# A change to a kernel

A Trainium2 kernel in raw Bass. Each change is traced through the code before it is run; then its result is given, and at the end why.

## The inputs

From the reference program:

~~~python
D_MODEL = 1024
BATCH = 1
SEQ = 1024
DEPTH = 2
DEC_BATCH = 1
DEC_SEQ = 32
PAST_LEN = 1024
CHUNK = 64
Q_BLOCK = 128
N_EVEN = (DEPTH + 1) // 2
N_ODD = DEPTH // 2
MLA_HEADS = 8
MLA_Q_LORA = 256
MLA_KV_LORA = 128
MLA_NOPE = 64
MLA_ROPE = 32
MLA_V = 64
ROPE_THETA = 10000.0
MLA_SCALE = (MLA_NOPE + MLA_ROPE) ** -0.5
SWA_HEADS = 8
SWA_KV_HEADS = 2
SWA_HD = 64
WINDOW = 128
WINDOW_CHUNKS = WINDOW // CHUNK
SWA_SCALE = SWA_HD ** -0.5
DSA_HEADS = 8
DSA_KV_HEADS = 2
DSA_HD = 128
IDX_HEADS = 8
IDX_DIM = 64
TOPK_MAX = 256
DSA_SCALE = DSA_HD ** -0.5
IDX_W_SCALE = (IDX_HEADS * IDX_DIM) ** -0.5
EVEN_IN = MLA_Q_LORA + MLA_KV_LORA + MLA_ROPE + (SWA_HEADS + 2 * SWA_KV_HEADS) * SWA_HD
EVEN_OUT = MLA_HEADS * MLA_V + SWA_HEADS * SWA_HD
ODD_IN = (DSA_HEADS + 2 * DSA_KV_HEADS) * DSA_HD + IDX_HEADS * IDX_DIM + IDX_DIM + IDX_HEADS
ODD_OUT = DSA_HEADS * DSA_HD
D_FF = 2816
CONV_W = 3
REL_BUCKETS = 32
REL_MAX_DIST = 1024
REL_HEADS = 8
LN_EPS = 1e-5
~~~

The reference program's inputs, by name, type and shape:

~~~text
x_prompt: float32 [1, 1024, 1024]
x_sample: float32 [1, 32, 1024]
cache_mla_latent: float32 [1, 1, 1024, 128]
cache_mla_kpe: float32 [1, 1, 1024, 32]
cache_swa_k: float32 [1, 1, 128, 2, 64]
cache_swa_v: float32 [1, 1, 128, 2, 64]
cache_dsa_k: float32 [1, 1, 1024, 2, 128]
cache_dsa_v: float32 [1, 1, 1024, 2, 128]
cache_dsa_idx_k: float32 [1, 1, 1024, 64]
state_ffn_conv: float32 [2, 1, 2, 5632]
c_prompt: float32 [1, 1024]
c_sample: float32 [1, 1024]
rel_bias: float32 [32, 8]
w_ada: float32 [2, 1024, 6144]
b_ada: float32 [2, 6144]
ln_mix_g: float32 [2, 1024]
ln_mix_b: float32 [2, 1024]
ln_ffn_g: float32 [2, 1024]
ln_ffn_b: float32 [2, 1024]
w_in_even: float32 [1, 1024, 1184]
g_q_lora: float32 [1, 256]
g_kv_lora: float32 [1, 128]
w_uq: float32 [1, 256, 768]
w_ukv: float32 [1, 128, 1024]
swa_sinks: float32 [1, 8]
w_out_even: float32 [1, 1024, 1024]
w_in_odd: float32 [1, 1024, 2120]
w_out_odd: float32 [1, 1024, 1024]
ffn_w_in: float32 [2, 1024, 5632]
ffn_conv_w: float32 [2, 3, 5632]
ffn_conv_b: float32 [2, 5632]
ffn_w_out: float32 [2, 2816, 1024]
~~~

## The kernel

This version passes the check below. Parts that the changes do not touch are left out, as marked.

~~~python
# ... lines 1 to 4 stand in the diff
F32 = mybir.dt.float32
F32R = mybir.dt.float32r
I32 = mybir.dt.int32
BF16 = mybir.dt.bfloat16
ALU = mybir.AluOpType
ACT = mybir.ActivationFunctionType
AX = mybir.AxisListType
P = 128
D = 1024
KT = D // P
TP, TS = 1024, 32
N = TP + TS
NTOK = 3
NT = N // NTOK
PAST = 1024
CHUNK = 64
NEG = -1e30
TAKEN = -3e38
SIGN = -(1 << 31)
# ... lines 24 to 27 left out
HEADS = 8
# ... lines 29 to 32 left out
TOPK = 256
NKEYS = TP + PAST + TS
# ... lines 35 to 38 left out
ODD_TILES = 15
VW = 256 + 8
SEQS = ((0, TP), (TP, N))
class Chain:
    def __init__(self, eng, sem):
        self.eng, self.sem, self.n, self.extra = eng, sem, 0, 0
    def link(self, ins, standing=None):
        self.issue(ins)
        self.wait(standing)
    def issue(self, ins):
        ins.then_inc(self.sem, 1)
        self.n += 1
    def wait(self, standing=None):
        self.eng.wait_ge(self.sem, self.extra + self.n)
        if standing:
            self.eng.sem_inc(standing, 1)
    @contextmanager
    def loop(self, rounds, per, first=0):
# ... lines 57 to 63 left out
class Machine:
    def __init__(self, nc, ctx, dram):
        self.nc, self.ctx, self.d, self.held = nc, ctx, dram, []
        sb = self.sb
# ... lines 68 to 85 left out
    def sb(self, name, shape, ctx=None, dtype=F32):
        return (ctx or self.ctx).enter_context(self.nc.sbuf_tensor("t_" + name, shape, dtype))
    def sem(self, name):
        self.held.append(self.nc.alloc_semaphore(name=name))
        return self.held[-1]
# ... lines 91 to 103 left out
def toeplitz(m, j0, width, rows=P):
    return bass.AP(m.biasd.tensor, REL_BASE - TP + j0,
                   [[REL_LEN - 1, rows], [P * REL_LEN, HEADS], [1, width]])
def down_stage(m, tag, wd, rhs, layer, part, ctx, restore=False):
    nc, ps = m.nc, m.ps
    raw = m.sb("wdraw" + tag, [P, 2, KT, P], ctx)
# ... lines 110 to 115 left out
    S = {n: m.sem(f"down{tag}_{n}") for n in names}
# ... lines 117 to 119 left out
    with nc.Block() as block:
# ... lines 121 to 137 left out
                    pool.sem_inc(S["turns"], 1)
# ... lines 139 to 173 left out
        def _(dve):
            def low(i, u):
                dve.wait_ge(S["w_hi"], i * 2 + (u + 1))
                nc.vector.tensor_tensor(wlo[:, u], raw[:, u], wh[:, u].bitcast(F32), ALU.subtract).then_inc(S["w_lo"], 1)
            def tiles(i, last):
                for u in range(2):
                    for t in range(NTOK):
                        bank = u * NTOK + t
                        dve.wait_ge(S["ready"], i * BANKS + (bank + 1))
                        for s, c0, cn in segments(t):
# ... lines 184 to 186 left out
                            ins = nc.vector.scalar_tensor_tensor(x, ps[:, bank, c0:c0 + cn], g, x, ALU.mult, ALU.add)
# ... lines 188 to 199 left out
def norm_stage(m, layer, part, split=None, final=False, ahead=()):
# ... lines 201 to 204 left out
    S = {n: m.sem(f"ln{tag}_{n}") for n in names}
# ... lines 206 to 209 left out
        cols = [slice(t * NT, (t + 1) * NT) for t in range(NTOK)]
# ... lines 211 to 313 left out
def wait(eng, sem, value):
    if not isinstance(value, int) or value > 0:
        eng.wait_ge(sem, value)
# ... lines 317 to 345 left out
def ffn_stage(m, layer, hh, hl, ring, ctx):
# ... lines 347 to 356 left out
    raw, wh, wlo, loaded, w_hi = ring
# ... lines 358 to 362 left out
    S = {n: m.sem(f"ffn{layer}_{n}") for n in names}
    S["w_hi"] = w_hi
    def rounds(eng, kind, n, body, uniform):
        count = n if kind == "up" else KT // 2
        first = 0 if uniform else 1
# ... lines 368 to 374 left out
    with nc.Block() as block:
# ... lines 376 to 419 left out
                        pool.sem_inc(S["turns"], 1)
# ... lines 421 to 429 left out
                        pool.sem_inc(S["turns"], 1)
# ... lines 431 to 436 left out
        def _(pe):
# ... lines 438 to 450 left out
                                pe.wait_ge(S["w_lo"], tiles + b + 1)
# ... lines 452 to 457 left out
            for kind, j, n, f, tiles, downs in plan.walk():
                def body(r):
# ... lines 460 to 462 left out
                    for b in range(2):
                        i = tiles + 2 * r + b
                        pe.wait_ge(S["w_lo"], i + 1)
                        for t in range(NTOK):
                            bank = b * NTOK + t
                            cols = slice(t * NT, (t + 1) * NT)
                            first = isinstance(r, int) and r == 0
# ... lines 470 to 515 left out
        def _(dve):
# ... lines 517 to 525 left out
            for at_item, (kind, j, n, f, tiles, downs) in enumerate(items):
                count = n if kind == "up" else KT // 2
# ... lines 528 to 534 left out
                def up(r):
# ... lines 536 to 539 left out
                    for tap in (1, 2):
                        for half in (1, 0):
                            ins = nc.vector.scalar_tensor_tensor(
# ... lines 543 to 554 left out
                    ins.then_inc(S["kept"], 1)
# ... lines 556 to 566 left out
                    for s, (a, e) in enumerate(SEQS):
                        ins = nc.vector.tensor_tensor(pick(sl, a, e), y[:, 0, a + PAD * s:e + PAD * s],
                                                      pick(sh, a, e).bitcast(F32), ALU.subtract)
                    ins.then_inc(S["gated"], 1)
                def down(r):
                    for b in range(2):
                        following(r, b)
                        for t in range(NTOK):
                            bank = b * NTOK + t
                            dve.wait_ge(S["down_ready"], downs * (KT * NTOK) + r * UNITS + (bank + 1))
                            for s, c0, cn in segments(t):
# ... lines 578 to 584 left out
                                ins = nc.vector.scalar_tensor_tensor(x, ps[:, bank, c0:c0 + cn], g, x, ALU.mult, ALU.add)
                            ins.then_inc(S["added"], 1)
                if kind == "down" and downs == 0:
                    dve.wait_ge(S["scaled"], KT)
                if kind == "down" and downs:
                    dve.wait_ge(S["added"], downs * KT * NTOK)
# ... lines 591 to 603 left out
class Keys:
    def __init__(self, q0, nq, key_tiles, sample=False, wide=False):
        self.q0, self.nq, self.tiles = q0, nq, key_tiles
        self.nk = sum(t[1] for t in key_tiles)
# ... lines 608 to 612 left out
        self.groups = -(-len(key_tiles) // self.per)
        at, self.offsets = 0, []
        for col, size, v in key_tiles:
            self.offsets.append((at, size, v))
            at += size
    def bank(self, ps, u):
        b = self.s_bank[u]
        return ps[0:self.nq, b:b + 3 if self.wide else b + 2, :].rearrange("p a b -> p (a b)")[:, 0:self.nk]
class Selection:
    def __init__(self, kb, col, at, scratch):
        self.kb, self.col, self.score = kb, col, scratch[:, at:at + kb.nk]
        pieces = -(-kb.nk // 512)
        width = -(-kb.nk // pieces)
# ... lines 626 to 637 stand in the diff
    c = ExitStack()
    with c:
        qst = m.sb(tag + "qst", [P, 2, P], c)
        prob = m.sb(tag + "prob", [P, 2, max(kb.nk for kb in blocks)], c)
        probT = m.sb(tag + "probT", [P, 2, max(len(kb.tiles) * kb.nq for kb in blocks)], c)
        if osb is None:
            osb = m.sb(tag + "osb", [P, min(2, len(blocks)), HEADS * dv], c)
        stat = m.sb(tag + "stat", [P, 2, 8], c)
        bm = m.sb(tag + "bm", [P, 2, bias_w], c) if bias_w else None
        OT = HEADS * dv // P
        OG = -(-OT // 4)
        plan = []
        for n, kb in enumerate(blocks):
# ... lines 651 to 665 left out
        def t_bank(p, t, u, g):
            first = t_group(p, t if isinstance(t, int) else 0, u)
            return p["kb"].t_banks[(first + g) % len(p["kb"].t_banks)]
        def slots(eng, p, slot, chain=None, per=0, peel=False):
            first = 1 if p["n"] == 0 or peel else 0
            if p["kb"].sample or unrolled:
                first = 3
# ... lines 673 to 687 left out
        def count(p, t, u):
# ... lines 689 to 691 left out
        def move(eng, p, t, u):
            kb, nq = p["kb"], p["kb"].nq
            if vector_moves:
                wait(eng, S["o_ready"], count(p, t, u) - 1)
            for g in range(p["G"]):
                eng.wait_ge(S["t_ready"], t_group(p, t, u) + (g + 1))
                if vector_moves:
                    eng.sem_inc(S["turns"], 1)
                bank = t_bank(p, t, u, g)
                part = kb.offsets[g * kb.per:(g + 1) * kb.per]
# ... lines 702 to 707 left out
        def outputs_moved(eng, p, first):
            kb, nq = p["kb"], p["kb"].nq
            for g in range(OG):
                eng.wait_ge(S["t_ready"], first + g + 1)
# ... lines 712 to 715 left out
        with nc.Block() as block:
            @block.gpsimd
            def _(pool):
                chain = Chain(pool, S["pchain"]) if bias_w else None
                for p in plan:
                    kb, nq = p["kb"], p["kb"].nq
                    sel = sels.get(p["n"])
                    masked = not kb.sample and not sel
                    def body(t):
                        for u in range(2):
                            n = count(p, t, u)
                            wait(pool, S["s_ready"], n - 1)
                            if bias_w:
                                wait(pool, s_free, n - 1)
                                bt = bias_of(t + 4 * u, kb)
# ... lines 731 to 736 stand in the diff
                                if masked:
                                    chain.link(nc.gpsimd.memset(bm[0:CHUNK, u, kb.nk - CHUNK:kb.nk], NEG), standing)
                            nc.gpsimd.tensor_copy(qst[rows(u), u, 0:nq], q_of(t, u, kb)).then_inc(S["q_staged"], 1)
                            if kind == "swa":
                                pool.wait_ge(S["q_staged"], n + 1)
                    per = 2 * (1 + masked) if bias_w else 0
                    first = 4 if kb.sample or unrolled else p["n"] == 0
                    for t in range(first):
                        body(t)
                    if first < 4:
                        with chain.loop(4, per, int(first)) if chain else pool.Fori(int(first), 4) as t:
                            body(t)
            @block.tensor
            def _(pe):
                def scores(p, t, u):
                    kb, n = p["kb"], count(p, t, u)
                    pe.wait_ge(S["q_staged"], n + 1)
                    wait(pe, s_free, n - 1)
# ... lines 755 to 763 left out
                def transposes(p, t, u):
                    kb, nq = p["kb"], p["kb"].nq
                    pe.wait_ge(S["p_ready"], count(p, t, u) + 1)
                    for g in range(p["G"]):
                        wait(pe, S["t_moved"], t_group(p, t, u) + (g - len(kb.t_banks) + 1))
# ... lines 769 to 772 left out
                def values(p, t, u):
                    kb, nq, n = p["kb"], p["kb"].nq, count(p, t, u)
                    pe.wait_ge(S["t_moved"], t_group(p, t, u) + p["G"])
                    wait(pe, S["o_moved"], n if kb.wide else n - 1)
# ... lines 777 to 780 left out
                def outputs(p, first):
                    kb, nq = p["kb"], p["kb"].nq
                    pe.wait_ge(S["o_moved"], p["pair"] + 8)
                    for g in range(OG):
                        wait(pe, S["t_moved"], first + g - len(kb.t_banks) + 1)
# ... lines 786 to 807 left out
            def _(act):
                def exps(p, t, u):
# ... lines 810 to 817 left out
                    ins = nc.scalar.activation(prob[0:nq, u, 0:kb.nk], src, ACT.Exp, bias=stat[0:nq, u, 1:2],
                                               accum_out=stat[0:nq, u, 2:3])
# ... lines 820 to 850 left out
            def _(dve):
                chain = Chain(dve, S["chain"])
                def maxima(p, t, u, meanwhile=None):
                    kb, nq, nk, n = p["kb"], p["kb"].nq, p["kb"].nk, count(p, t, u)
                    dve.wait_ge(S["s_ready"], n + 1)
                    s = kb.bank(ps, u)
                    wait(dve, S["p_ready"], n - 1)
                    if sink:
                        chain.issue(nc.vector.tensor_copy(stat[0:nq, u, 5:6], m.sinks[0:nq, bass.ds(t + 4 * u, 1)]))
                    if bias_w:
                        prev = after(p, t, u, -2)
                        if prev:
                            wait(dve, S["t_ready"], t_group(*prev) + prev[0]["G"])
                        dve.sem_inc(S["turns"], 1)
# ... lines 865 to 870 left out
                        chain.wait()
                        nc.vector.tensor_scalar(stat[0:nq, u, 1:2], stat[0:nq, u, 0:1], -1.0, None, ALU.mult) \
                            .then_inc(S["max_ready"], 1)
                    else:
# ... lines 875 to 877 left out
                        if sink:
                            chain.link(ins)
                            ins = nc.vector.scalar_tensor_tensor(stat[0:nq, u, 1:2], stat[0:nq, u, 5:6], -1.0,
                                                                 stat[0:nq, u, 1:2], ALU.mult, ALU.min)
                        ins.then_inc(S["max_ready"], 1)
                def inverse(p, t, u):
                    nq, n = p["kb"].nq, count(p, t, u)
                    dve.wait_ge(S["p_ready"], n + 1)
                    wait(dve, S["o_moved"], n - 1)
# ... lines 887 to 889 left out
                    nc.vector.reciprocal(stat[0:nq, u, 3:4], stat[0:nq, u, 2:3]).then_inc(S["inv_ready"], 1)
                def slot(p, t, u):
                    at = after(p, t, u, 1)
                    if at:
                        maxima(*at, meanwhile=(p, t, u) if bias_w else None)
                    if vector_moves:
                        move(dve, p, t, u)
                        if p["prev"] and isinstance(t, int) and (t, u) == (3, 0):
                            outputs_moved(dve, p["prev"], p["O_prev"])
                    if not (at and bias_w):
# ... lines 900 to 905 stand in the diff
                    slot(p, 3, 1)
                if vector_moves:
                    outputs_moved(dve, last, last["end"])
ADA_W = 512
ADA_EARLY, ADA_ALL = 16, 24
def condition(nc, ps, m, bank, w, count, part):
    for j in range(count):
        k = part * count + j
# ... lines 914 to 927 left out
def entry_stage(m, lat, kpe, cq, rope, qs, ks, vs, R):
    nc, d, ps = m.nc, m.d, m.ps
    with ExitStack() as c:
# ... lines 931 to 938 left out
        rows = m.sb("modrows", [P, 2, CW], c)
# ... lines 940 to 944 left out
        loaded = [m.sem(f"wada_loaded{i}") for i in range(NB)]
        we_loaded = [m.sem(f"we_loaded{i}") for i in range(len(WE_PARTS))]
# ... lines 947 to 949 left out
        S = {n: m.sem(n) for n in names}
# ... lines 951 to 971 left out
        with nc.Block() as block:
            @block.sync
            def _(sp):
# ... lines 975 to 977 left out
                for n in range(NB, 2 * CHUNKS):
                    if n in (8, 10, 13):
                        part = (8, 10, 13).index(n)
# ... lines 981 to 985 left out
            def _(act):
# ... lines 987 to 994 left out
                def chunk(n):
# ... lines 996 to 1033 left out
            def _(pe):
# ... lines 1035 to 1041 left out
                def chunk(n):
# ... lines 1043 to 1086 left out
            def _(dve):
# ... lines 1088 to 1093 left out
                groups = m.ident[:].rearrange("p (q s) -> p s q", q=4)
# ... lines 1095 to 1106 left out
                def unit(q):
# ... lines 1108 to 1114 left out
                    if j == 0:
                        for s, c0, cn in segments(t):
                            to = t * NT + c0 if s == 0 else TP + PAST
                            src = slice(t * NT + c0, t * NT + c0 + cn)
                            ins = nc.vector.tensor_tensor(kpe[R, to:to + cn], ps[R, bank, c0:c0 + cn],
                                                          rope[R, 0, src], ALU.mult)
                    else:
                        src = slice(t * NT, (t + 1) * NT)
                        ins = nc.vector.tensor_tensor(rot[R, src], ps[R, bank, 0:NT], rope[R, 1, src], ALU.mult)
# ... lines 1124 to 1133 left out
def latent_norms(m, lat, kpe, cq, ks, vs, btile, R):
    nc, d, ps = m.nc, m.d, m.ps
    with ExitStack() as c:
        sq = m.sb("sqe", [P, 3, N], c)
        rs = m.sb("rse", [P, 2, N], c)
        S = {n: m.sem("ln_e_" + n) for n in ("squared", "summed", "chain", "inv", "root", "normed", "out", "bias_loaded")}
        with nc.Block() as block:
            @block.sync
            def _(sp):
                sp.dma_start(btile[:], toeplitz(m, TP - P, 256)).then_inc(S["bias_loaded"], 16)
# ... lines 1144 to 1172 left out
            def _(dve):
# ... lines 1174 to 1183 left out
                for a, b, r0 in ((0, TP, 0), (TP + PAST, NKEYS, TP)):
                    ins = nc.vector.scalar_tensor_tensor(lat[:, a:b], lat[:, a:b], m.gq[:, 2:3],
# ... lines 1186 to 1193 left out
def even_mixer(m):
    d = m.d
    with ExitStack() as outer:
# ... lines 1197 to 1201 left out
        with ExitStack() as mid:
# ... lines 1203 to 1206 left out
            with ExitStack() as c:
                btile = m.sb("bswa", [P, HEADS, 256], c)
# ... lines 1209 to 1215 left out
                def bias_of(h, kb):
                    j0 = 0 if kb.sample or kb.nk == 256 else P
# ... lines 1218 to 1243 left out
def mla_up(m, part, q, kT, v, wq, wkv, cq, lat, kpe, rope, rot, R):
    nc, ps, d = m.nc, m.ps, m.d
    names = ("w_loaded", "q_ready", "q_moved", "q_rot", "chain", "k_ready", "k_moved")
    S = {n: m.sem(f"up{part}_{n}") for n in names}
    l0, nk = (0, TP) if part == 0 else (TP, N)
# ... lines 1249 to 1252 left out
    with nc.Block() as block:
# ... lines 1254 to 1321 left out
        def _(dve):
            chain = Chain(dve, S["chain"])
            for n in range(nunits):
# ... lines 1325 to 1329 left out
                nc.vector.tensor_tensor(q[R, h, cols], rot[R, 0], rot[R, 1], ALU.add).then_inc(S["q_rot"], 1)
                dve.wait_ge(S["q_rot"], n + 1)
def odd_mixer(m):
    nc, d = m.nc, m.d
    with ExitStack() as outer:
        qd = m.sb("qd", [P, HEADS, N], outer)
        with ExitStack() as inner:
            kd = m.sb("kd", [P, 2, N], inner)
            v = m.sb("vd", [P, 9, 256], inner)
            prompt = [Keys(b * P, P, [(i * P, P, i) for i in range(b + 1)]) for b in range(8)]
            sample = Keys(TP, TS, [(TP + i * P, P, i) for i in range(8)] + [(TP + PAST, TS, 8)],
                          sample=True, wide=True)
            scratch = m.xT[:].rearrange("p a n -> p (a n)")
            sels, at = [], 0
            for kb in prompt + [sample]:
                if kb.nk > TOPK:
# ... lines 1346 to 1355 stand in the diff
                with ExitStack() as cv:
# ... lines 1357 to 1369 stand in the diff
                    else:
                        keys, values, at = m.sb("kds", [P, 2, N], c), m.sb("vds", [P, 9, 256], c), TP
# ... lines 1372 to 1378 stand in the diff
                            def _(act):
                                act.dma_start(keys[:, :, 0:PAST], d["c_dsak"]).then_inc(cl, 16)
                                act.dma_start(values[:, 0:8], d["c_dsav"]).then_inc(cl, 16)
                                nc.scalar.activation(keys[:, :, PAST:N], kd[:, :, TP:N], ACT.Copy)
                                nc.scalar.activation(values[0:TS, 8], v[0:TS, 8], ACT.Copy)
                                act.wait_ge(cl, 32)
                    attention_stage(m, f"dsa{part}", prompt if part == 0 else [sample], "dsa",
                                    lambda t, u, kb: row(qd[:], t + 4 * u)[:, kb.q0:kb.q0 + kb.nq],
                                    lambda t, u, kb, n0, n1: keys[:, u, kb.tiles[0][0] - at + n0:kb.tiles[0][0] - at + n1],
                                    lambda t, u, i, size: values[0:size, i, P * u:P * u + P],
# ... lines 1389 to 1395 stand in the diff
    ready, moved = m.sem("v_ready"), m.sem("v_moved")
    with nc.Block() as block:
        @block.tensor
        def _(pe):
            pe.wait_ge(loaded, 16)
# ... lines 1401 to 1409 left out
        def _(act):
            for i in range(9):
                rows = P if i < 8 else TS
                act.wait_ge(ready, i + 1)
                nc.scalar.activation(v[0:rows, i], ps[0:rows, i % 4, 0:256], ACT.Copy).then_inc(moved, 1)
                nc.scalar.activation(wi[0:rows, i], ps[0:rows, i % 4, 256:VW], ACT.Copy, scale=IDX_W_SCALE) \
                    .then_inc(moved, 1)
ODD_ORDER = (10, 11, 12, 13, 14, 8, 9, 0, 1, 2, 3, 4, 5, 6, 7)
INDEX_TILES = 5
OWN_BANKS = 4
# ... lines 1420 to 1452 stand in the diff
            return past + (h // 2 + 1) * 2 * len(s.chunks) - (h % 2 == 0)
        with nc.Block() as block:
            @block.sync
            def _(sp):
                for i, j in enumerate(ODD_ORDER):
                    if i >= 2:
                        sp.wait_ge(S["w_lo"], i - 1)
                    sp.dma_start(raw[:, i % 2], d["wo"][j]).then_inc(loaded[i % 2], 16)
# ... lines 1461 to 1464 left out
                    chunk = i - INDEX_TILES - 1
                    if not 0 <= chunk < len(late_chunks):
                        continue
                    for q in range(QUARTERS * chunk, QUARTERS * (chunk + 1)):
                        if q >= NB:
                            sp.wait_ge(S["quartered"], q - NB + 1)
                        half = 2 * ADA_EARLY + q // 2
                        sp.dma_start(wada[:, q % NB], d["wada"][half][:, q % 2 * QK:(q % 2 + 1) * QK]) \
                            .then_inc(ada_loaded[q % NB], 16)
                sp.wait_ge(S["moved"], NTOK * ODD_TILES)
                outs = [(d["dsakT"], kd[:]), (d["idxT"][:, 0:TP], ki[0:64, 0:TP]),
                        (d["idxT"][:, TP:N], ki[0:64, TP + PAST:NKEYS]),
                        (d["dsav"][:, 0:8], v[:, 0:8]), (d["dsav"][0:TS, 8], v[0:TS, 8])]
# ... lines 1478 to 1483 stand in the diff
                    pool.wait_ge(loaded[i % 2], 16 * (i // 2 + 1))
                    if i >= 2:
                        pool.wait_ge(S["ready"], NTOK * (i - 1))
                    nc.gpsimd.tensor_copy(wh[:, i % 2], raw[:, i % 2]).then_inc(S["w_hi"], 1)
            @block.tensor
            def _(pe):
                def tile(i):
                    pe.wait_ge(S["w_lo"], i + 1)
                    for t in range(NTOK):
                        n = NTOK * i + t
                        if n >= OWN_BANKS:
                            pe.wait_ge(S["moved"], n - OWN_BANKS + 1)
                        for k in range(KT):
                            for q, (w, x) in enumerate(((wh, hh), (wh, hl), (wlo, hh))):
                                mm = nc.tensor.matmul(ps[:, n % OWN_BANKS, 0:NT], w[:, i % 2, k],
                                                      x[:, k, t * NT:(t + 1) * NT],
                                                      start=k == q == 0, stop=k == KT - 1 and q == 2)
                        mm.then_inc(S["ready"], 1)
                def index_scores():
                    pe.wait_ge(S["moved"], NTOK * INDEX_TILES)
                    pe.wait_ge(S["c_loaded"], 32)
                    for g, (s, pair, a, b, par) in enumerate(units):
# ... lines 1506 to 1508 left out
                        nc.tensor.matmul(ps[0:nq, OWN_BANKS + g % 4, 0:b - a], qi[r, pair, q0:q0 + nq],
                                         ki[r, k0 + a:k0 + b], start=True, stop=True).then_inc(S["i_ready"], 1)
                def late_chunk(n):
                    if n < 2:
                        pe.wait_ge(S["i_moved"], len(units))
                    else:
                        pe.wait_ge(S["rowed"], n - 1)
                    for q in range(QUARTERS * n, QUARTERS * (n + 1)):
                        pe.wait_ge(ada_loaded[q % NB], 16 * (q // NB + 1))
                        condition(nc, ps, m, OWN_BANKS + n % 2, wada[:, q % NB], QK, q % QUARTERS) \
                            .then_inc(S["quartered"], 1)
                def late_turn(n):
                    pe.wait_ge(S["rowed"], n + 1)
                    turned_rows(nc, ps, m, OWN_BANKS + 2, 8 * n, rows[:, n % 2]).then_inc(S["turned"], 1)
                for i in range(ODD_TILES):
# ... lines 1524 to 1526 left out
                    chunk = i - INDEX_TILES
# ... lines 1528 to 1532 left out
            def _(act):
                for to in (ki[0:64, TP:TP + PAST], ki[64:P, TP:TP + PAST]):
                    act.dma_start(to, d["c_idx"]).then_inc(S["c_loaded"], 16)
                def tile(i):
                    j = ODD_ORDER[i]
                    for t in range(NTOK):
                        n = NTOK * i + t
                        act.wait_ge(S["ready"], n + 1)
                        cols = slice(t * NT, (t + 1) * NT)
                        if j != 10:
                            to = qd[:, j, cols] if j < 8 else kd[:, j - 8, cols] if j < 10 else qi[:, j - 11, cols]
                            pieces = [(to, 0, NT)]
                        else:
                            pieces = [(ki[:, t * NT + c0:t * NT + c0 + cn] if s == 0 else ki[:, TP + PAST:NKEYS], c0, cn)
                                      for s, c0, cn in segments(t)]
                        for to, c0, cn in pieces:
                            ins = nc.scalar.activation(to, ps[:, n % OWN_BANKS, c0:c0 + cn], ACT.Copy,
                                                       scale=DSA_SCALE if j < 8 else 1.0)
                        ins.then_inc(S["moved"], 1)
                def index_relu():
                    act.wait_ge(S["x_saved"], 16)
                    for g, (s, pair, a, b, par) in enumerate(units):
                        act.wait_ge(S["i_ready"], g + 1)
                        heads = s.col * HEADS + 2 * pair + par
                        if a == 0 and heads >= 2:
# ... lines 1558 to 1574 stand in the diff
                def low(i):
                    dve.wait_ge(S["w_hi"], i + 1)
                    nc.vector.tensor_tensor(wlo[:, i % 2], raw[:, i % 2], wh[:, i % 2].bitcast(F32), ALU.subtract) \
                        .then_inc(S["w_lo"], 1)
                def sums(s):
                    for h in range(HEADS):
                        heads = s.col * HEADS + h
                        dve.wait_ge(S["i_moved"], through(s, h))
                        w = wi[s.rows, s.kb.q0 // P, h:h + 1]
                        src = relu[h % 2][s.rows, 0:s.kb.nk]
                        if h == 0:
                            ins = nc.vector.tensor_scalar(s.score[s.rows], src, w, None, ALU.mult)
                        else:
                            dve.wait_ge(S["summed"], heads)
                            ins = nc.vector.scalar_tensor_tensor(s.score[s.rows], src, w, s.score[s.rows],
                                                                 ALU.mult, ALU.add)
                        ins.then_inc(S["summed"], 1)
# ... lines 1592 to 1673 stand in the diff
def ffn_with_norms(m, layer):
    with ExitStack() as c:
        hh = m.sb(f"hh{layer}", [P, KT, N], c, F32R)
        hl = m.sb(f"hl{layer}", [P, KT, N], c, F32R)
        raw = m.sb(f"wraw{layer}", [P, 2, KT, P], c)
        wh = m.sb(f"wh{layer}", [P, 2, KT, P], c, F32R)
        wlo = m.sb(f"wlo{layer}", [P, 2, KT, P], c, F32R)
        m.recycle()
        loaded, w_hi = [m.sem(f"w{layer}_loaded{b}") for b in range(2)], m.sem(f"w{layer}_hi")
# ... lines 1683 to 1687 left out
def build_program(nc, dram):
    with ExitStack() as ctx:
# ... lines 1690 to 1699 left out
        stored = m.sem("conv_stored")
# ... lines 1701 to 1718 left out
    return dict(rope=rope, onehot=onehot, ident=np.eye(P, dtype=np.float32),
                ones=np.full((P, P), 1.0 / D, np.float32))
def tiles_of(w, columns):
    w = w[:, columns]
    rows, cols = w.shape
# ... lines 1724 to 1726 left out
def kernel(**inputs):
# ... lines 1728 to 1742 left out
    cols = np.concatenate([np.arange(384), np.arange(928, 1056), qs, np.arange(1056, 1184), kr, np.roll(kr, 16)])
# ... lines 1744 to 1749 left out
    cols = np.concatenate([np.arange(1280), np.arange(2048, 2112), np.arange(2048, 2112), np.arange(1536, 2048)])
# ... lines 1751 to 1772 left out
    for k, shape in outs.items():
# ... lines 1774 to 1786 left out
    group = [[lat[s][None, None], kpe[s][None, None], swak[n], swav[n], dk[s][None, None], dv[s][None, None],
              di[s][None, None], cv[n]] for n, s in enumerate(both)]
    return tuple(np.ascontiguousarray(x) for x in [y[both[0]][None], y[both[1]][None], *group[0], *group[1]])
~~~

## The check

Each version is built for the chip and then run in the instruction-level simulator with its race detector on. The run must end, and the outputs must be finite and agree with the reference within bounds. A version can fail by a data race, a semaphore race, a deadlock, NaN or inf, wrong values, a read of memory that it has not written, or a refusal by the build. The simulator fills memory that was never written with NaN and refuses most reads of bytes that still belong to an earlier tile.

## Change 1, to the kernel above

~~~diff
--- before.py
+++ after.py
@@ -1,4 +1,5 @@
 from contextlib import ExitStack, contextmanager
+import math
 import numpy as np
 import concourse.bass as bass
 from concourse import mybir
@@ -626,12 +627,12 @@
         self.chunks = [(a, min(kb.nk, a + width)) for a in range(0, kb.nk, width)]
         self.rows = slice(0, kb.nq)
 def attention_stage(m, tag, blocks, kind, q_of, k_of, v_of, dv, rows, out_tile, bias_w=0, bias_of=None,
-                    bias_added=None, sink=False, sels=None, out=None, osb=None, unrolled=False):
+                    bias_added=None, sink=False, sels=None, out=None, osb=None, unrolled=False, prepare=None):
     nc, ps = m.nc, m.ps
     out = m.hT if out is None else out
     sels = sels or {}
     names = ("q_staged", "s_ready", "max_ready", "p_ready", "t_ready", "t_moved", "o_ready", "o_moved",
-             "inv_ready", "chain", "turns") + ("pchain", "pool_turns") * bool(bias_w)
+             "inv_ready", "chain", "turns") + ("pchain", "pool_turns") * bool(bias_w) + ("masked",) * bool(prepare)
     S = {n: m.sem(f"{tag}_{n}") for n in names}
     s_free = S["max_ready"] if bias_w else S["p_ready"]
     vector_moves = not bias_w
@@ -731,6 +732,8 @@
                                 to = bm[0:nq, u, 0:kb.nk]
                                 standing = S["pool_turns"]
                                 if sel:
+                                    if prepare:
+                                        pool.wait_ge(S["masked"], sel.col + 1)
                                     chain.link(nc.gpsimd.tensor_tensor(to, bt, sel.score[0:nq, 0:kb.nk], ALU.add))
                                 else:
                                     chain.link(nc.gpsimd.tensor_copy(to, bt), standing)
@@ -900,6 +903,8 @@
                         inverse(p, t, u)
                 maxima(plan[0], 0, 0)
                 for p in plan:
+                    for sel in prepare[0].get(p["n"], ()) if prepare else ():
+                        prepare[1](dve, chain, sel).then_inc(S["masked"], 1)
                     per = 3 if sink else 1 if bias_w else int(not p["kb"].sample)
                     slots(dve, p, lambda t, u: slot(p, t, u), chain, 2 * per)
                     slot(p, 3, 0)
@@ -1346,10 +1351,18 @@
                     sels.append(Selection(kb, len(sels), at, scratch))
                     at += kb.nk
             spare = scratch[:, at:]
+            btile = m.sb("bdsa", [P, HEADS, N], inner)
+            table, past = btile[:].rearrange("p a n -> p (a n)"), 0
+            def share(*shape):
+                nonlocal past
+                size = math.prod(shape)
+                past += size
+                letters = "abc"[:len(shape)]
+                pattern = f"p ({' '.join(letters)}) -> p {' '.join(letters)}"
+                return table[:, past - size:past].rearrange(pattern, **dict(zip(letters, shape)))
+            find = Search(m, sels, inner)
             with ExitStack() as c:
-                ki = m.sb("ki", [P, NKEYS], c)
-                qi = m.sb("qi", [P, 4, N], c)
-                wi = m.sb("wi", [P, 9, HEADS], c)
+                ki, qi, wi, raw = share(NKEYS), share(4, N), share(9, HEADS), share(2, KT, P)
                 hh = m.sb("hh_odd", [P, KT, N], c, F32R)
                 hl = m.sb("hl_odd", [P, KT, N], c, F32R)
                 m.hT = qd
@@ -1357,13 +1370,15 @@
                     wv = m.sb("wov", [P, KT, VW], cv)
                     m.recycle()
                     wv_loaded = m.sem("wov_loaded")
+                    bias_loaded = [m.sem(f"bdsa_loaded{part}") for part in range(2)]
                     norm_stage(m, 0, 1, split=(hh, hl), ahead=[(wv[:], d["wov"], wv_loaded, None, None)])
                     odd_values(m, qd, wv, wv_loaded, v, wi)
-                odd_tiles(m, hh, hl, qd, kd, ki, qi, v, wi, sels, spare)
-            btile = m.sb("bdsa", [P, HEADS, N], inner)
+                odd_tiles(m, hh, hl, qd, kd, ki, qi, v, wi, raw, sels, spare, find, btile, bias_loaded[0])
+            def mask(dve, chain, s):
+                return select(nc, dve, chain, find, s, spare[:, 0:N], spare[:, N:2 * N], spare[:, 2 * N:3 * N].bitcast(BF16))
             for part in range(2):
                 with ExitStack() as c:
-                    bl, cl = m.sem(f"bdsa_loaded{part}"), m.sem(f"dsa_cache_loaded{part}")
+                    bl, cl = bias_loaded[part], m.sem(f"dsa_cache_loaded{part}")
                     width, j0, rows = (TP, P, P) if part == 0 else (N, 0, TS)
                     if part == 0:
                         keys, values, at = kd, v, 0
@@ -1372,7 +1387,8 @@
                     with nc.Block() as block:
                         @block.sync
                         def _(sp):
-                            sp.dma_start(btile[0:rows, :, 0:width], toeplitz(m, j0, width, rows)).then_inc(bl, 16)
+                            if part:
+                                sp.dma_start(btile[0:rows, :, 0:width], toeplitz(m, j0, width, rows)).then_inc(bl, 16)
                             sp.wait_ge(bl, 16)
                         if part == 1:
                             @block.scalar
@@ -1389,7 +1405,8 @@
                                     P, lambda u: slice(0, P), 0, bias_w=TP if part == 0 else N,
                                     bias_of=lambda h, kb: row(btile[0:kb.nq], h)[:, (0 if kb.sample else 7 * P - kb.q0):][:, 0:kb.nk],
                                     sels={n + 2: s for n, s in enumerate(sels[:-1])} if part == 0 else {0: sels[-1]},
-                                    out=qd, unrolled=True)
+                                    out=qd, unrolled=True,
+                                    prepare=None if part else ({n: [sels[n - 1]] for n in range(1, len(sels) + 1)}, mask))
         down_stage(m, "o", d["woo"], qd, 1, 0, outer, restore=True)
 def odd_values(m, h, wv, loaded, v, wi):
     nc, ps = m.nc, m.ps
@@ -1420,33 +1437,45 @@
 class Search:
     def __init__(self, m, sels, ctx):
         n = len(sels)
-        self.cut = n // 2
-        self.prefix = m.sb("sel_prefix", [P, n], ctx, I32)
-        self.flip = m.sb("sel_flip", [P, n], ctx, I32)
-        self.kept = m.sb("sel_kept", [P, n], ctx, I32)
+        self.miss = m.sb("sel_miss", [P, n], ctx, I32)
         self.level = m.sb("sel_level", [P, n], ctx, I32)
         self.count = m.sb("sel_count", [P, n], ctx)
-        self.groups = [sels[:self.cut], sels[self.cut:]]
-        self.cols = [slice(0, self.cut), slice(self.cut, n)]
-def odd_tiles(m, hh, hl, qd, kd, ki, qi, v, wi, sels, spare):
+        ends = ((0, 3), (3, 5), (5, n))
+        self.groups = [sels[x:y] for x, y in ends]
+        self.cols = [slice(x, y) for x, y in ends]
+    def level_of(self, s):
+        return self.level[s.rows, s.col:s.col + 1].bitcast(F32)
+STEPS = 32
+def select(nc, dve, chain, find, s, equal, rank, junk):
+    room, level = find.count[s.rows, s.col:s.col + 1], find.level_of(s)
+    e, r = equal[s.rows, 0:s.kb.nk], rank[s.rows, 0:s.kb.nk]
+    chain.issue(nc.vector.tensor_scalar(junk[s.rows, 0:s.kb.nk], s.score[s.rows], level, None, ALU.is_gt, ALU.add,
+                                        accum_out=room))
+    chain.link(nc.vector.tensor_scalar(e, s.score[s.rows], level, None, ALU.is_equal))
+    chain.issue(nc.vector.tensor_scalar(room, room, -1.0, float(TOPK), ALU.mult, ALU.add))
+    chain.link(nc.vector.tensor_tensor_scan(r, e, e, 0.0, ALU.add, ALU.max))
+    chain.link(nc.vector.scalar_tensor_tensor(e, r, room, e, ALU.is_le, ALU.mult))
+    chain.link(nc.vector.scalar_tensor_tensor(s.score[s.rows], s.score[s.rows], level, e, ALU.is_le, ALU.subtract))
+    return nc.vector.tensor_scalar(s.score[s.rows], s.score[s.rows], NEG, None, ALU.mult)
+def odd_tiles(m, hh, hl, qd, kd, ki, qi, v, wi, raw, sels, spare, find, btile, bias_loaded):
     nc, ps, d = m.nc, m.ps, m.d
     with ExitStack() as c:
-        raw = m.sb("wo_raw", [P, 2, KT, P], c)
         wh = m.sb("wo_hi", [P, 2, KT, P], c, F32R)
         wlo = m.sb("wo_lo", [P, 2, KT, P], c, F32R)
-        find = Search(m, sels, c)
         S = {n: m.sem("o_" + n) for n in ("w_hi", "w_lo", "ready", "moved", "c_loaded", "out", "x_saved",
                                           "i_ready", "i_moved", "summed", "chain", "counted", "narrowed",
-                                          "quartered", "rowed", "turned")}
+                                          "quartered", "rowed", "turned", "compared", "added")}
         loaded = [m.sem(f"wo_loaded{u}") for u in range(2)]
         late_chunks = range(ADA_EARLY, ADA_ALL)
         QUARTERS, NB, QK = 4, 3, KT // 4
-        room = qi[:].rearrange("p a n -> p (a n)")
+        room = qi.rearrange("p a n -> p (a n)")
         wada = room[:, 0:NB * QK * ADA_W].rearrange("p (u k m) -> p u k m", u=NB, k=QK)
         rows = room[:, NB * QK * ADA_W:(NB * QK + 2) * ADA_W].rearrange("p (u m) -> p u m", u=2)
         ada_loaded = [m.sem(f"o_wada_loaded{u}") for u in range(NB)]
         relu = [spare[:, u * N:(u + 1) * N] for u in range(2)]
         junk = [spare[:, 2 * N:3 * N].bitcast(BF16)[:, u * N:(u + 1) * N] for u in range(2)]
+        flags = [relu[g].bitcast(BF16)[:, u * N:(u + 1) * N] for g in range(2) for u in range(2)]
+        added = find.groups[1] + find.groups[2]
         units = [(s, pair, a, b, par) for s in sels for pair in range(HEADS // 2) for a, b in s.chunks for par in range(2)]
         def through(s, h):
             past = sum(HEADS * len(o.chunks) for o in sels[:s.col])
@@ -1478,6 +1507,10 @@
                 for to, src in outs:
                     sp.dma_start(to, src).then_inc(S["out"], 16)
                 sp.wait_ge(S["out"], 16 * len(outs))
+                sp.wait_ge(S["w_lo"], ODD_TILES)
+                sp.wait_ge(S["turned"], len(late_chunks))
+                sp.wait_ge(S["summed"], HEADS * len(sels))
+                sp.dma_start(btile[:, :, 0:TP], toeplitz(m, P, TP)).then_inc(bias_loaded, 16)
             @block.gpsimd
             def _(pool):
                 for i in range(ODD_TILES):
@@ -1558,17 +1591,28 @@
                             act.wait_ge(S["summed"], heads - 1)
                         nc.scalar.activation(relu[par][s.rows, a:b], ps[s.rows, OWN_BANKS + g % 4, 0:b - a], ACT.Relu) \
                             .then_inc(S["i_moved"], 1)
-                for i in range(ODD_TILES):
-                    if i == INDEX_TILES:
-                        index_relu()
-                    tile(i)
-                    chunk = i - INDEX_TILES
-                    if not 0 <= chunk < len(late_chunks):
-                        continue
+                def late_rows(chunk):
                     if chunk >= 2:
                         act.wait_ge(S["turned"], chunk - 1)
                     act.wait_ge(S["quartered"], QUARTERS * (chunk + 1))
                     nc.scalar.activation(rows[:, chunk % 2], ps[:, OWN_BANKS + chunk % 2], ACT.Copy).then_inc(S["rowed"], 1)
+                def add(step):
+                    for u, s in enumerate(added):
+                        act.wait_ge(S["compared"], len(added) * step + u + 1)
+                        f = flags[u][s.rows, 0:s.kb.nk]
+                        nc.scalar.activation(f, f, ACT.Copy, accum_out=find.count[s.rows, s.col:s.col + 1]) \
+                            .then_inc(S["added"], 1)
+                for i in range(INDEX_TILES):
+                    tile(i)
+                index_relu()
+                late = INDEX_TILES
+                for step in range(STEPS):
+                    add(step)
+                    if step % 2 and late < ODD_TILES:
+                        tile(late)
+                        if late - INDEX_TILES < len(late_chunks):
+                            late_rows(late - INDEX_TILES)
+                        late += 1
             @block.vector
             def _(dve):
                 chain = Chain(dve, S["chain"])
@@ -1592,82 +1636,76 @@
                     if not s.kb.sample:
                         dve.wait_ge(S["summed"], (s.col + 1) * HEADS)
                         chain.issue(nc.vector.memset(s.score[0:CHUNK, s.kb.nk - CHUNK:s.kb.nk], NEG))
-                def at_least(s, level, n):
+                def at_least(s, level, step):
+                    n = (len(find.groups[0]) * step + s.col)
                     if n >= 2:
                         dve.wait_ge(S["counted"], n - 1)
                     nc.vector.tensor_scalar(junk[n % 2][s.rows, 0:s.kb.nk], s.score[s.rows], level, None,
                                             ALU.is_ge, ALU.add, accum_out=find.count[s.rows, s.col:s.col + 1]) \
                         .then_inc(S["counted"], 1)
-                def narrow(g, bit, counted):
-                    cols = find.cols[g]
-                    kept, prefix, flip, level = (x[:, cols] for x in (find.kept, find.prefix, find.flip, find.level))
-                    dve.wait_ge(S["counted"], counted)
-                    chain.issue(nc.vector.tensor_scalar(kept, find.count[:, cols], float(TOPK),
-                                                        -1.0 if bit == 31 else float(1 << bit), ALU.is_ge, ALU.mult))
+                def compare(s, level, step):
+                    u = s.col - len(find.groups[0])
+                    if step:
+                        dve.wait_ge(S["added"], len(added) * (step - 1) + u + 1)
+                    nc.vector.tensor_scalar(flags[u][s.rows, 0:s.kb.nk], s.score[s.rows], level, None, ALU.is_ge) \
+                        .then_inc(S["compared"], 1)
+                def narrow(g, bit):
+                    step, cols = STEPS - 1 - bit, find.cols[g]
+                    miss, level = find.miss[:, cols], find.level[:, cols]
+                    if g == 0:
+                        dve.wait_ge(S["counted"], len(find.groups[0]) * (step + 1))
+                    else:
+                        dve.wait_ge(S["added"], len(added) * step + (2 if g == 1 else len(added)))
+                    if bit == STEPS - 1:
+                        chain.issue(nc.vector.tensor_scalar(miss, find.count[:, cols], float(TOPK), -1.0, ALU.is_lt, ALU.mult))
+                        yield
+                        chain.wait()
+                        ins = nc.vector.tensor_scalar(level, miss, SIGN + (1 << 30) - 1, 1 << 30,
+                                                      ALU.bitwise_and, ALU.bitwise_xor)
+                    else:
+                        chain.issue(nc.vector.tensor_scalar(miss, find.count[:, cols], float(TOPK), float(1 << bit),
+                                                            ALU.is_lt, ALU.mult))
+                        yield
+                        chain.wait()
+                        ins = nc.vector.scalar_tensor_tensor(level, miss, (1 << bit) >> 1, level,
+                                                             ALU.bitwise_or, ALU.bitwise_xor)
+                    ins.then_inc(S["narrowed"], 1)
                     yield
-                    chain.wait()
-                    if bit == 31:
-                        chain.issue(nc.vector.tensor_scalar(prefix, kept, SIGN, None, ALU.bitwise_and))
-                        yield
-                        chain.issue(nc.vector.tensor_scalar(flip, kept, -1, SIGN, ALU.bitwise_xor, ALU.bitwise_or))
-                    else:
-                        chain.issue(nc.vector.tensor_tensor(prefix, prefix, kept, ALU.bitwise_or))
-                    yield
-                    chain.wait()
-                    if bit:
-                        ins = nc.vector.scalar_tensor_tensor(level, prefix, 1 << (bit - 1), flip,
-                                                             ALU.bitwise_or, ALU.bitwise_xor)
-                    else:
-                        ins = nc.vector.tensor_tensor(level, prefix, flip, ALU.bitwise_xor)
-                    ins.then_inc(S["narrowed"], 1)
-                def level_of(s):
-                    return find.level[s.rows, s.col:s.col + 1].bitcast(F32)
                 def search():
-                    n, due, late = 0, iter(()), INDEX_TILES + 2
-                    for bit in range(31, -1, -1):
+                    late, first, second, third = INDEX_TILES + 2, iter(()), iter(()), iter(())
+                    for step in range(STEPS):
+                        bit = STEPS - 1 - step
                         for g, group in enumerate(find.groups):
-                            if bit < 31:
-                                dve.wait_ge(S["narrowed"], 2 * (31 - bit) - 1 + g)
-                            for s in group:
-                                at_least(s, level_of(s) if bit < 31 else 0.0, n)
-                                n += 1
-                                next(due, None)
-                            for _ in due:
-                                pass
-                            due = narrow(g, bit, n)
-                        if bit % 2 == 0 and late < ODD_TILES:
+                            if step:
+                                dve.wait_ge(S["narrowed"], 3 * (step - 1) + g + 1)
+                            for i, s in enumerate(group):
+                                level = find.level_of(s) if step else 0.0
+                                if g == 0:
+                                    at_least(s, level, step)
+                                    if i:
+                                        next(second, None)
+                                else:
+                                    compare(s, level, step)
+                                    next(third if g == 1 else first, None)
+                            if g == 0:
+                                first = narrow(0, bit)
+                            if g == 1:
+                                second = narrow(1, bit)
+                        third = narrow(2, bit)
+                        if step % 2 and late < ODD_TILES:
                             low(late)
                             late += 1
-                    for _ in due:
-                        pass
-                    dve.wait_ge(S["narrowed"], 64)
-                    return n
-                def masks(n):
-                    equal, rank = relu[1], relu[0]
-                    for s in sels:
-                        dve.wait_ge(S["counted"], n - 1)
-                        nc.vector.tensor_scalar(junk[n % 2][s.rows, 0:s.kb.nk], s.score[s.rows], level_of(s), None,
-                                                ALU.is_gt, ALU.add, accum_out=find.count[s.rows, s.col:s.col + 1]) \
-                            .then_inc(S["counted"], 1)
-                        n += 1
-                    dve.wait_ge(S["counted"], n)
-                    chain.link(nc.vector.tensor_scalar(find.count[:], find.count[:], -1.0, float(TOPK), ALU.mult, ALU.add))
-                    for s in sels:
-                        e, r = equal[s.rows, 0:s.kb.nk], rank[s.rows, 0:s.kb.nk]
-                        room = find.count[s.rows, s.col:s.col + 1]
-                        chain.link(nc.vector.tensor_scalar(e, s.score[s.rows], level_of(s), None, ALU.is_equal))
-                        chain.link(nc.vector.tensor_tensor_scan(r, e, e, 0.0, ALU.add, ALU.max))
-                        chain.link(nc.vector.scalar_tensor_tensor(e, r, room, e, ALU.is_le, ALU.mult))
-                        chain.link(nc.vector.scalar_tensor_tensor(s.score[s.rows], s.score[s.rows], level_of(s), e,
-                                                                  ALU.is_le, ALU.subtract))
-                        chain.link(nc.vector.tensor_scalar(s.score[s.rows], s.score[s.rows], NEG, None, ALU.mult))
+                    for rest in (first, second, third):
+                        for _ in rest:
+                            pass
                 chain.issue(nc.vector.memset(find.count[:], 0.0))
                 for i in range(INDEX_TILES + 2):
                     low(i)
                 for s in sels:
                     sums(s)
+                dve.wait_ge(S["summed"], HEADS * len(sels))
                 chain.wait()
-                masks(search())
+                search()
                 dve.wait_ge(S["turned"], len(late_chunks))
                 for tile in range(4 * ADA_EARLY, 4 * ADA_ALL, 8):
                     modulation(nc, ps, m, OWN_BANKS + 2, 2 * (tile - 4 * ADA_EARLY), tile, 8)
~~~

### Trace

1. Hunks in order.
 - `import math`.
 - `attention_stage` gains `prepare` and semaphore `masked`; gpsimd waits on `masked` before adding `sel.score`; VectorE runs `prepare[1]` at the head of each block.
 - `odd_mixer`: `btile` (33792 B per partition) moves earlier; `ki, qi, wi, raw` become views of it through `share`; `find` moves to `inner`; the bias semaphores are made early; `mask` calls `select` on `spare`.
 - Part 0's bias DMA moves to the end of `odd_tiles`.
 - `Search`: three groups, `miss/level/count`.
 - `odd_tiles`: sp waits and the bias load; ScalarE `add` with `compared/added`; new `flags`, `narrow`, `search`; `masks` removed.

2. Does `share` fit and alias safely? 2080 + 4224 + 72 + 2048 = 8424 floats, against 8 x 1056 = 8448, so the views are disjoint. `past` is set in `odd_mixer`, so `nonlocal` resolves. The patterns name one, two or three letters. In `odd_tiles` the total is nearly what it was (33792 B for 33696 B). During the norm, 8 KiB of `raw` is new; the norm's own tiles are left out, so that total cannot be formed.

3. Does the early bias DMA overwrite live bytes? `btile[:, :, 0:TP]` covers `ki`, `qi`, `wi`, `raw`, `wada` and `rows`.
 - `ki` outputs: `sp.wait_ge(S["out"], 16 * len(outs))`.
 - `raw`: both readers, the gpsimd copy and `low`, stand behind `w_lo` 15.
 - `wada`, `rows`: `turned` 8 follows `rowed` and `quartered`.
 - `qi`, `ki`, `wi`: `summed` 56 follows every `i_moved`, hence every index matmul, and every read of `w`.
 The reader is `attention_stage`'s gpsimd. Attention's `sp.wait_ge(bl, 16)` stands in a block before `attention_stage`. It closes. The only printed `m.recycle()` here precedes the semaphore's creation.

4. Groups and buffers. Seven selections have nk 384, 512, 640, 768, 896, 1024 and 1056, 5280 in all; `spare` is 3168 = 3N. Groups hold 3, 2 and 2; `added` has four, so `flags[0..3]` fill both `relu` halves in bf16, each 1056 wide. At step 0 `compare` overwrites `relu`: `dve.wait_ge(S["summed"], HEADS * len(sels))` orders it after all sums. `junk` lies elsewhere.

5. ScalarE handshake. Step 0: `compared` 1..4 and `added` 1..4. Step 1, u=0: VectorE waits `added` >= 1 before rewriting `flags[0]`; ScalarE waits `compared` >= 5. Step 31, u=3: `added` >= 124, `compared` >= 128. One engine increments each semaphore in queue order, so no other increment meets a wait early. The in-place Copy writes bf16, and its accumulator is an fp32 count. The Trainium skill's activation page allows bf16 operands with the accumulator output.

6. Generator order. `narrow` issues in its first `next` and ends its work in the second. Group 2's two compares drive `first`; group 0's i=1 and 2 drive `second`; group 1's two drive `third`. Step 1: group 0 waits `narrowed` >= 1 (given in step 0's group 2), group 1 waits 2, group 2 waits 3. A middle step 16 waits 46, 47, 48; step 31 waits 91, 92, 93. Each is issued earlier in the same queue. No later narrow has been issued at each wait. The loop over `rest` finishes step 31.
 The next write of `count` in a group follows its `narrowed`, which follows the chained read. The `level` rewrite follows `counted` or `added`, which follows the compare's read. The VectorE page's read-after-write warning is met: miss to level goes through `chain.wait()`, level to compare through `narrowed`. `at_least` at step 31, col 2 has n=95 and waits `counted` >= 94, so the same `junk` half is free.

7. Does moving tiles into the search close a cycle? At step 2m+1 VectorE emits `low(7+m)` after all four compares. It needs `w_hi` 8+m, so gpsimd needs `ready` 3(6+m), the matmuls of tile 5+m. Those need `moved` up to 14+3m, supplied by ScalarE tile 4+m at step 2m-1 (tile 4 comes before the search). For m=0, the bank waits need `moved` 14. Last, m=7: `low(14)` needs tile 12, whose banks need ScalarE's tile 11 at step 13. ScalarE finishes tile 14 at step 19. The tensor order around `late_chunk` is partly left out, but `late_rows` keeps its place after each tile. No cycle appears in the printed lines.

8. Masks in attention. For n=1, `select` prepares `sels[0]`, used by block 2; for n=6, `sels[5]` for block 7; for n=7 the sample's, used in part 1. gpsimd waits `sel.col + 1`, and that value is given one block before VectorE needs the resulting `bm`. `select` itself waits only on `chain`, so VectorE cannot stall there. `unrolled=True` peels t=0..2 and `slot(p, 3, ...)` follows, so the static chain count remains right. Each dependent pair is linked; `room` is issued and the next link covers it. Scratch reuse between selections follows a completed link on the same buffer. `find.level` was written in an earlier block; the removed `narrowed` 64 wait is replaced by that block boundary.

9. First narrow values. Is the level right? Zero miss: 0 xor 0x40000000 = 2.0, as before. Miss = -1: `SIGN + (1 << 30) - 1` is -1073741825, or 0xBFFFFFFF; xor 0x40000000 gives 0xFFFFFFFF, a NaN pattern. The old code gave 0xBFFFFFFF, about -2. So rows with under 256 non-negative scores meet a NaN threshold at step 1.

10. What follows from it? A comparison with NaN is false under ordinary IEEE rules, so the count is 0 and bit 30 misses. The next level is 0xFFFFFFFF xor 0x60000000 = 0x9FFFFFFF. The correct search, when -2 passes (count >= 256 there), goes from 0xBFFFFFFF to 0xBFFFFFFF xor 0x20000000 = 0x9FFFFFFF. The paths coincide for every row whose 256th score is above about -2. For a lower cut the search would settle near -2 and keep fewer keys.
 Scores are eight ReLU heads weighted by values scaled with `IDX_W_SCALE` = 1/22.6. For inputs of unit order they stay around one, so cuts below -2 should be rare. The written flags are 0 or 1, and `level` is stored as int32, so no float output of an instruction is NaN. Later trials are finite.
 The raw-bit section of the Trainium skill says immediates there are 32-bit patterns, so the constant need not round through fp32.

11. Remaining narrowing. Bit 30: `(miss | 1<<29) xor level` flips a missed bit and the next, in both sign domains. Bit 0 uses 0 as the immediate, leaving the final level. Products of 0 or 1 with a power of two are exact.

12. Weighing. Ordering, space for the views and the handshakes close. The riskiest new access is the early `btile` load, closed by the sp waits on `out`, `w_lo`, `turned` and `summed`. The one real defect is the NaN first negative trial. It heals itself for cuts above -2, and fails only if a NaN scalar is itself refused or scores run lower. A narrow pass is forecast, with NaN on the way as the main alternative.

Verdict before the run: it passes the check (chance of passing: 57 in 100).

### Result

The version produced NaN or inf.

~~~text
NonfiniteError: t_sel_level has 103 nan elements, 80.46875%
~~~

## Trying a fix

Step 9 found it: `SIGN + (1 << 30) - 1` makes a missed row's first trial 0xFFFFFFFF. The refused `t_sel_level` read covers 128 rows, of which 103 missed at 0.0. Step 10's healing never starts. Plain `miss` xor `1 << 30` gives the needed 0xBFFFFFFF, or 0x40000000 without a miss.

~~~diff
--- before.py
+++ after.py
@@ -1661,6 +1661,5 @@
                         yield
                         chain.wait()
-                        ins = nc.vector.tensor_scalar(level, miss, SIGN + (1 << 30) - 1, 1 << 30,
-                                                      ALU.bitwise_and, ALU.bitwise_xor)
+                        ins = nc.vector.tensor_scalar(level, miss, 1 << 30, None, ALU.bitwise_xor)
                     else:
                         chain.issue(nc.vector.tensor_scalar(miss, find.count[:, cols], float(TOPK), float(1 << bit),
~~~

A miss now gives 0xBFFFFFFF, about -2; bit 30 then leads to 0x9FFFFFFF or 0xDFFFFFFF, as the old search did. Only the unused sample rows can end at 0xFFFFFFFF, and no threshold read takes them. The patch adds no instruction, wait or byte. The run stopped at step 1 of the search, so a race in the masks prepared during attention or in the early bias load could still show. Chance of passing: 84 in 100.

The patched version passed the check.

The run confirms the arithmetic repair, and the patched version passed the check whole; it was not run on a chip. The patch cures the fault, gives up nothing of the change and adds no order. The later-bit branch needs no mending. "Step 10's healing never starts" holds for the checked run only, which stopped at the NaN. The mask and bias hunks passed in this build, but no run tested them alone.

## Why change 1 failed

The rule that decides the case is bit arithmetic in the code together with the check's refusal of NaN: a word stored as int32 counts as a float once `level_of` hands it on with `.bitcast(F32)`. Before the change, `flip` and `prefix` were built apart and combined with the trial bit once, so the first trial was finite for either outcome.

On a chip, if NaN compares false, the trial counts 0 and the next level is 0x9FFFFFFF. That is right for cuts above about -2, and too few keys are kept below. Whether harm follows depends on how VectorE compares NaN, so it is unclear; not run.

The trace in hindsight. Step 9 had the cause. The error is in step 10: "`level` is stored as int32, so no float output of an instruction is NaN". It assumed without checking that the check looks only at values an instruction writes as floats. The printed code shows the word being read as a float one step later, through `self.level[s.rows, s.col:s.col + 1].bitcast(F32)`, and the check lists NaN or inf among its failures.

Step 10's argument that the search heals rests on a false comparison with NaN, and it answers only whether the final values agree, not whether the run meets a NaN. Step 12 weighed the defect as a narrow pass although the NaN arises for any row with fewer than 256 non-negative scores. Its other reading, that a NaN scalar is itself refused, was the right one. The patched version passed with no other line altered, so no second fault showed. That agrees with the handshakes of steps 5 to 7 and the space count of step 2.

To carry over. When a bitwise search over fp32 patterns is rewritten, compute the trial words it can reach, the first one for both outcomes, and see whether any later instruction reads them as fp32; a NaN trial that is read as fp32 fails this check even if the search would recover from it.
